# A change to a kernel

A Trainium2 kernel in raw Bass. Each change is traced through the code before it is run; then its result is given, and at the end why.

## The inputs

From the reference program:

~~~python
D_MODEL = 2048
BATCH = 1
SEQ = 256
DEPTH = 1
MIX_WIDTH = D_MODEL
DIFF_WIDTH = MIX_WIDTH // 2
MLA_WIDTH = MIX_WIDTH - DIFF_WIDTH
DIFF_HEAD_DIM = 64
DIFF_V_DIM = 2 * DIFF_HEAD_DIM
DIFF_HEADS = DIFF_WIDTH // DIFF_V_DIM
DIFF_ROT_DIM = DIFF_HEAD_DIM // 4
ROPE_THETA = 500000.0
LAMBDA_INIT_STD = 0.1
MLA_V_DIM = 128
MLA_HEADS = MLA_WIDTH // MLA_V_DIM
MLA_NOPE_DIM = 128
MLA_ROPE_DIM = 64
MLA_ROPE_THETA = 10000.0
Q_LORA_RANK = D_MODEL // 4
KV_LORA_RANK = D_MODEL // 8
D_FF = 4 * D_MODEL
Q_BLOCK = 128
NORM_EPS = 1e-6
N_MOD = 6
DIFF_Q_COLS = DIFF_HEADS * 2 * DIFF_HEAD_DIM
DIFF_K_COLS = DIFF_HEADS * 2 * DIFF_HEAD_DIM
DIFF_V_COLS = DIFF_HEADS * DIFF_V_DIM
IN_COLS = DIFF_Q_COLS + DIFF_K_COLS + DIFF_V_COLS + Q_LORA_RANK + KV_LORA_RANK + MLA_ROPE_DIM
HEAD_DIM = 128
MOBA_HEADS = 8
MOBA_BLOCK = 256
MOBA_TOPK = 3
DSA_HEADS = 8
IDX_HEADS = 16
IDX_DIM = 64
DSA_TOPK_MAX = 256
D_FF_2 = 4 * D_MODEL
ROPE_THETA_2 = 10000.0
Q_CHUNK = 32
RMS_EPS = 1e-6
def setup_inputs(seed=0):
    out = dict(first_inputs(seed))
    for name, value in second_inputs(seed + 1).items():
        if name != "x":
            out[name + "_2"] = value
    return out
def setup_inputs(seed=0):
    import zlib
    import numpy as np
    out = dict(_drawn_inputs(seed))
    spreads = {}
    factors = {'g_norm_mix': 5.476,
     'lambda_q1': 3.966,
     'lambda_k1': 5.527,
     'lambda_q2': 8.0,
     'lambda_k2': 8.0,
     'g_diff_sub': 4.765,
     'g_q_a': 8.0,
     'g_kv_a': 6.742,
     'g_norm_ffn': 2.827,
     'g_pre_mix_2': 2.905,
     'g_post_mix_2': 16.339,
     'g_pre_ffn_2': 49.662,
     'g_post_ffn_2': 89.151}
    for name, (base, spread) in spreads.items():
        noise = np.random.default_rng([zlib.crc32(name.encode()), seed]).standard_normal(out[name].shape)
        drawn = base * np.exp(spread * noise) if base else spread * noise
        out[name] = __import__('jax').numpy.asarray(drawn.astype(out[name].dtype))
    for name, factor in factors.items():
        out[name] = (out[name] * factor).astype(out[name].dtype)
    return out
~~~

## The kernel

This version passes the check below. Parts that the changes do not touch are left out, as marked.

~~~python
from contextlib import ExitStack
import numpy as np
import concourse.bass as bass
from concourse import mybir
ALU = mybir.AluOpType
ACT = mybir.ActivationFunctionType
AX = mybir.AxisListType
F32 = mybir.dt.float32
F32R = mybir.dt.float32r
I32 = mybir.dt.int32
P = 128
D = 2048
S = 256
QT = S // P
KT = D // P
# ... lines 16 to 24 left out
TOPK = S // 4
IDX_SCALE = IDX_DIM ** -0.5 * IDX_HEADS ** -0.5
NEG = -1e30
NEG_INDEX = -3e38
TAKEN = -3.4e38
# ... lines 30 to 33 left out
FULL, HALF = KT // CK, KT // CK // 2
# ... lines 35 to 45 left out
    first, chunk, group = {}, 0, 0
    for name, groups, chunks in phases:
        first[name] = (chunk, group)
        chunk, group = chunk + chunks, group + groups
    first["end"] = (chunk, group)
    return first
def constants():
# ... lines 53 to 72 left out
    causal = np.where(later, np.float32(NEG), np.float32(0))
# ... lines 74 to 97 left out
def build(nc, A, out, at):
# ... lines 99 to 108 left out
    with ctx:
# ... lines 110 to 119 left out
        cross = sb("cross", [P, 4, S])
# ... lines 121 to 128 left out
        tables = sb("tables", [P, 4, S])
        wi = sb("wi", [P, QT, IDX_HEADS])
        top8 = sb("top8", [P, QT, 8])
        work = sb("work", [P, 7, 4 * S])
        with nc.sbuf_tensor("proj", [P, 56, S], F32) as proj:
# ... lines 134 to 136 left out
        ps = ctx.enter_context(nc.psum_tensor("ps", [P, 8, 512], F32))
# ... lines 138 to 163 left out
        MQ, MK, MV, SQ, SK, SV, QI = 0, 8, 16, 24, 32, 40, 48
# ... lines 165 to 177 left out
        ada_used, acc_cleared, seg_reduced, mod_ready = (sem(n) for n in ("ada_used", "acc_cleared", "seg_reduced", "mod_ready"))
# ... lines 179 to 191 left out
        p_turned, pT_ready, pv_done, o_stored = (sem(n) for n in ("p_turned", "pT_ready", "pv_done", "o_stored"))
# ... lines 193 to 202 left out
        KINDS = {"diff": (0, 4), "mla": (4, 2), "moba": (6, 2), "dsa": (8, 2)}
# ... lines 204 to 223 left out
        def _(sp):
# ... lines 225 to 296 left out
            groups(first["v2a"][0], 0, w, 4 * NC, FULL)
            loop("qk2b", w, 6 * NC, 2)
            groups(first["v2b"][0], 0, w, 10 * NC, FULL)
# ... lines 300 to 305 left out
            loop("moba", tiled["w_moba_out_2"], 0, 2, HALF)
            loop("dsa", tiled["w_dsa_out_2"], 0, 2, HALF)
# ... lines 308 to 316 left out
        def _(pool):
            step = [0]
# ... lines 319 to 329 left out
            def link(ins):
                step[0] += 1
                ins.then_inc(pool_step, 1)
                pool.wait_ge(pool_step, step[0])
# ... lines 334 to 341 left out
            for k, inv in enumerate(("inv_m", "inv_d")):
                link(nc.gpsimd.tensor_scalar(ang[0], pos, const(inv), None, ALU.mult))
                for s, lead in enumerate((0.25, 0.0)):
# ... lines 345 to 356 left out
                    pool.wait_ge(pool_step, step[0])
# ... lines 358 to 361 left out
        def _(act):
# ... lines 363 to 369 left out
            def group(n, g, per=FULL, d=0, dg=0, kind="plain", up=0, dup=0, tile=None):
                for c in range(per):
                    split_chunk(n + c + SPLIT, d)
                if kind == "up":
                    act.wait_ge(acts_ready, split0["ffn" if up < 4 * QUARTERS else "preffn"] + 4)
                    act.wait_ge(squared, up + 1 + dup)
                    nc.scalar.activation(f_acts[:, tile, 0:S], cross[:, :, :], ACT.Copy).then_inc(ff_hi, 1)
                if kind == "gate":
                    act.wait_ge(weights_used, n + per + d)
                    act.wait_ge(group_out, g + dg)
                    nc.scalar.activation(cross[:, :, :], out_banks(g), ACT.Exp, scale=-1.0).then_inc(gate_exp, 1)
# ... lines 381 to 404 left out
            def norm_split(name, tile0=0, shift=None):
                tiles, p0 = norm_tiles[name], split0[name]
                for q in range(-(-tiles // 4)):
                    a, b = 4 * q, min(4 * q + 4, tiles)
                    act.wait_ge(normed, p0 + q + 1)
                    if shift is None:
                        nc.scalar.activation(acts[:, tile0 + a:tile0 + b, 0:S], norm_tmp[:, a:b, :], ACT.Copy).then_inc(n_hi, 1)
# ... lines 412 to 430 left out
            nc.scalar.activation(tables[:, :, :], tables[:, :, :], ACT.Sin).then_inc(sin_ready, 1)
# ... lines 432 to 434 left out
            act.wait_ge(mod_ready, 2)
            norm_split("mix", shift=0)
            for phase, groups in (("qk1", 4), ("v1", 2), ("qlat", 1), ("kvlat", 1)):
                n0, g0 = first[phase]
# ... lines 439 to 456 left out
            def attention(kind, q0, v0):
                it0, its = KINDS[kind]
                per = 2 if kind == "diff" else 4
                with act.Fori(it0 + 1, it0 + 1 + its) as step:
                    i = step - (it0 + 1)
                    act.wait_ge(group_out, first["out1" if kind in ("diff", "mla") else "gates"][1])
                    nc.scalar.activation(v_st[:, :, 0:per * P], vtok(v0)[:, :, bass.ds(i * (per * P), per * P)], ACT.Copy)\
                        .then_inc(staged, 1)
                    for t in range(QT):
                        s = ps[:, 2 * t:2 * t + 2, :].rearrange("p b (j n) -> p (b j) n", n=S)
                        if kind in ("moba", "dsa"):
                            s = scores[t]
                        act.wait_ge(neg_max, i * 2 + (2 * it0 + t + 1))
                        for j in range(4):
                            last = nc.scalar.activation(scores[t][:, j, :], s[:, j, :], ACT.Exp, bias=small[:, t, 1, j:j + 1],
                                                        scale=SCALE[kind], accum_out=small[:, t, 2, j:j + 1])
                        last.then_inc(exp_done, 1)
                    for t in range(QT):
                        act.wait_ge(p_turned, i * 2 + (2 * it0 + t + 1))
                        nc.scalar.activation(pT[:, :, 0:per, t * P:(t + 1) * P],
                                             ps[:, 4 + 2 * t:6 + 2 * t, :].rearrange("p k (j n) -> p k j n", n=P)[:, :, 0:per, :],
                                             ACT.Copy).then_inc(pT_ready, 1)
                    act.wait_ge(group_out, first["out1" if kind in ("diff", "mla") else "gates"][1])
                    act.wait_ge(pv_done, step)
                    nc.scalar.activation(proj[:, bass.ds(i * per + q0, per), :],
                                         ps[:, 4:4 + per // 2, :].rearrange("p b (j n) -> p (b j) n", n=S), ACT.Copy).then_inc(o_stored, 1)
            act.wait_ge(mod_ready, 4)
            attention("diff", DQ, DV)
            act.wait_ge(o_stored, 4)
            for h in range(2):
                nc.scalar.activation(work[:, h, :], proj[:, DQ + 4 * h:DQ + 4 * h + 4, :], ACT.Square).then_inc(dn_sq, 1)
            root(head_root, head_mean)
            for h in range(2):
                act.wait_ge(dn_normed, h + 1)
                nc.scalar.activation(acts[:, 4 * h:4 * h + 4, 0:S], work[:, 4 + h, :].rearrange("p (j n) -> p j n", n=S), ACT.Copy).then_inc(dn_hi, 1)
            act.wait_ge(o_split, 1)
            attention("mla", QN, VM)
            def split_o(tile, src, m):
                act.wait_ge(o_stored, m)
# ... lines 496 to 500 left out
            act.wait_ge(mod_ready, 5)
            norm_split("ffn", shift=3)
            def feed_forward(phase, up0, name, src):
                n0, g0 = first[phase]
                def up_groups(n, g, k, dn, dg, dk):
                    with act.Fori(0, 2) as i:
                        for u in range(2):
                            group(n + FULL * u, g + u, FULL, dn + i * (2 * FULL), dg + i * 2, kind="up", up=k + u, dup=dk + i * 2,
                                  tile=bass.ds(i * 8 + 4 * u, 4))
                with act.Fori(0, QUARTERS - 1) as q:
                    up_groups(n0, g0, up0, q * (8 * FULL), q * 8, q * 4)
                    with act.Fori(0, 2) as i:
# ... lines 513 to 516 left out
                squared_groups(phase, name, src, 8 * e + 4)
# ... lines 518 to 523 left out
            act.wait_ge(mod_ready, 9)
            norm_split("premix", shift=6)
            loop("qk2a", 2)
            n0, g0 = first["v2a"]
            for u in range(2):
                group(n0 + FULL * u, g0 + u)
            loop("qk2b", 2)
            for phase, groups in (("v2b", 2), ("qi2", 2), ("ki2", 1)):
                n0, g0 = first[phase]
# ... lines 533 to 546 stand in the diff
            split_o(0, proj[:, MQ:MQ + 8, :], 8)
            split_o(8, proj[:, SQ:SQ + 8, :], 10)
            loop("moba", 2, HALF)
            loop("dsa", 2, HALF)
# ... lines 551 to 559 left out
            act.wait_ge(mod_ready, 11)
# ... lines 561 to 568 left out
        def _(dve):
            links = [0]
            V = nc.vector
            def link(ins):
                links[0] += 1
                ins.then_inc(dve_link, 1)
                dve.wait_ge(dve_link, links[0])
# ... lines 576 to 581 left out
            def start_ada(u, n, d=None):
                acc = ada_acc(n // KT)
                if d is None:
                    col, d = silu[:, n:n + 1], 0
                else:
                    col = silu[:, bass.ds(d * START + n % KT, 1)]
# ... lines 588 to 590 left out
                V.scalar_tensor_tensor(acc, start_ring[u], col, acc, ALU.mult, ALU.add).then_inc(ada_used, ADA)
            def ada(u, n, place, d=0, dcol=None):
                col = n % KT + KT * (n // KT >= N_MOD)
                col = silu[:, bass.ds((d if dcol is None else dcol) + col, 1)]
                part = work[:, bass.ds(place + u, 1), :]
                dve.wait_ge(ada_landed[u], 16 * (n - 2 * KT + 1) + d * 16)
                dve.wait_ge(ada_used, ADA * (n - 1) + u + 1 + d * ADA)
                V.scalar_tensor_tensor(part, ada_ring[u][:, :].unsqueeze(1), col, part, ALU.mult, ALU.add).then_inc(ada_used, 1)
            def clear(k, acc, reduced=0):
                if reduced:
                    dve.wait_ge(seg_reduced, reduced)
                V.memset(ada_acc(acc), 0.0).then_inc(acc_cleared, 1)
                dve.wait_ge(acc_cleared, k + 1)
            def finish(seg):
                dve.wait_ge(seg_reduced, seg + 1)
                b = VEC["b_ada"] + seg * KT
                V.tensor_tensor(mods[:, seg * KT:(seg + 1) * KT], ps[:, 5 + seg % 3, 0:KT], vecs[:, b:b + KT], ALU.add).then_inc(mod_ready, 1)
            def group(n, g, per=FULL, d=0, dg=0, tiles=4, adas=(), out=None, middle=None):
                halves = ADA * len(adas)
                for c in range(per):
                    split_chunk(n + c + SPLIT, d)
                    for h in range(c * halves // per, (c + 1) * halves // per):
                        ada(h % ADA, *adas[h // ADA])
                    if middle is not None and c == MIDDLE:
                        middle()
                dve.wait_ge(weights_used, n + per + d)
                out(out_banks(g, tiles))
            def plain(dst):
                def run(left):
                    V.tensor_copy(dst, left).then_inc(group_out, 1)
                return run
# ... lines 622 to 625 left out
            def residual(tiles, gate):
                def run(left):
                    for j, tile in enumerate(tiles):
                        last = V.scalar_tensor_tensor(xT[:, tile, :], left[:, j, :], mod(gate, tile), xT[:, tile, :], ALU.mult, ALU.add)
                    last.then_inc(group_out, 1)
                return run
            def up(tile, k, dk):
                def run(left):
                    V.tensor_scalar(cross[:, :, :], left, 0.0, None, ALU.max).then_inc(relued, 1)
                    dve.wait_ge(relued, k + 1 + dk)
                    V.tensor_tensor(cross[:, :, :], cross[:, :, :], left, ALU.mult).then_inc(squared, 1)
                    dve.wait_ge(ff_hi, k + 1 + dk)
                    V.tensor_tensor(f_acts[:, tile, S:2 * S], cross[:, :, :], f_acts[:, tile, 0:S].bitcast(F32), ALU.subtract)\
                        .then_inc(group_out, 1)
                return run
            def down(tile):
                def run(left):
                    V.tensor_tensor(y[:, tile, :], y[:, tile, :], left, ALU.add).then_inc(group_out, 1)
                return run
            def gates(tile, k, dk):
                def run(left):
                    dve.wait_ge(gate_exp, k + 1 + dk)
                    V.tensor_scalar(cross[:, :, :], cross[:, :, :], 1.0, None, ALU.add).then_inc(gate_plus, 1)
                    dve.wait_ge(gate_plus, k + 1 + dk)
                    V.reciprocal(proj[:, tile, :], cross[:, :, :]).then_inc(group_out, 1)
                return run
# ... lines 652 to 655 left out
            def add_gated(tile, other, k, dk):
                def run(left):
                    dve.wait_ge(group_out, first["dsa"][1] + k + dk)
                    V.tensor_tensor(cross[:, :, :], proj[:, other, :], left, ALU.mult).then_inc(gated, 1)
                    dve.wait_ge(gated, k + 1 + dk)
                    V.tensor_tensor(proj[:, tile, :], proj[:, tile, :], cross[:, :, :], ALU.add).then_inc(group_out, 1)
                return run
            def loop(phase, pairs, out, per=FULL, n_ada=0, m0=0, place=0):
                n0, g0 = first[phase]
                with dve.Fori(0, pairs) as i:
                    for u in range(2):
                        adas = [(m0 + u * n_ada + k, place, i * (2 * n_ada), i * (2 * n_ada)) for k in range(n_ada)]
# ... lines 668 to 670 left out
            def add_squares(name, q):
                dve.wait_ge(sq_ready, piece0[name] + q + 1)
                if q:
                    dve.wait_ge(sq_added, adds0[name] + q - 1) if adds0[name] + q > 1 else None
                    V.tensor_tensor(sq_sum, sq_sum, sq_piece[q % 2][:, :, :], ALU.add).then_inc(sq_added, 1)
            def total(name, q):
                dve.wait_ge(sq_added, adds0[name] + q - 1)
                dve.wait_ge(sq_ready, piece0[name] + q + 1)
                V.tensor_tensor(sq_sum, sq_sum, sq_piece[q % 2][:, :, :], ALU.add).then_inc(sq_added, 1)
# ... lines 680 to 683 left out
            def inverse_root(total, share, dst, mean, tmp):
                roots[0] += 1
                V.tensor_scalar(mean, total, share, EPS, ALU.mult, ALU.add).then_inc(mean_ready, 1)
# ... lines 687 to 692 left out
            def norm_split(name, src, scale, shift, tile0=0):
                tiles, p0 = norm_tiles[name], split0[name]
                pieces = [(4 * q, min(4 * q + 4, tiles)) for q in range(-(-tiles // 4))]
                def low(q):
# ... lines 697 to 701 left out
                    else:
                        for t in range(a, b):
                            last = V.scalar_tensor_tensor(acts[:, tile0 + t, S:2 * S], norm_tmp[:, t, :], shift(t),
                                                          acts[:, tile0 + t, 0:S].bitcast(F32), ALU.add, ALU.subtract)
# ... lines 706 to 715 left out
            def scale_cols(k, g, seg):
                link(V.scalar_tensor_tensor(cols[:, k, :], mods[:, seg * KT:(seg + 1) * KT], 1.0, vecs[:, VEC[g]:VEC[g] + KT],
                                            ALU.add, ALU.mult))
                return lambda t: cols[:, k, t:t + 1]
            cos_m, sin_m, cos_d, sin_d = (tables[:, k, :] for k in range(4))
            cos128, sin128, cos64, sin64 = (const(n) for n in ("cos128", "sin128", "cos64", "sin64"))
            ropes = [0]
            def rope(x, cos, sin):
# ... lines 724 to 727 left out
                V.tensor_tensor(cross[:, 0:n, :], rot, spread(sin, n), ALU.mult).then_inc(rope_step, 1)
                V.tensor_tensor(x, x, spread(cos, n), ALU.mult).then_inc(rope_step, 1)
                dve.wait_ge(rope_step, 2 * k + 2)
                V.tensor_tensor(x, x, cross[:, 0:n, :], ALU.add).then_inc(roped, 1)
# ... lines 732 to 737 left out
            link(V.tensor_tensor(lam_work[0:1, 0:128].rearrange("p (a n) -> p a n", a=2), lr[:, :, 0, :], lr[:, :, 1, :], ALU.mult))
            V.tensor_reduce(lam_work[0:1, 128:130], lam_work[0:1, 0:128].rearrange("p (a n) -> p a n", a=2), AX.X, ALU.add).then_inc(lam_exp_in, 1)
            dve.wait_ge(silu_exp, 1)
            dve.wait_ge(vecs_ready, 1)
            link(V.tensor_scalar(silu[:, 0:2 * KT], silu[:, 0:2 * KT], 1.0, None, ALU.add))
            link(V.reciprocal(silu[:, 0:2 * KT], silu[:, 0:2 * KT]))
            link(V.tensor_tensor(silu[:, 0:2 * KT], silu[:, 0:2 * KT], vecs[:, VEC["c"]:VEC["c"] + 2 * KT], ALU.mult))
            link(V.tensor_copy(silu[:, 2 * KT:3 * KT], silu[:, KT:2 * KT]))
            dve.wait_ge(lam_exp, 1)
            link(V.tensor_tensor(lam_work[0:1, 132:133], lam_work[0:1, 131:132], lam_work[0:1, 130:131], ALU.subtract))
            V.tensor_scalar(lam_work[0:1, 133:134], lam_work[0:1, 132:133], -LAMBDA_INIT, None, ALU.add).then_inc(lam_row, 1)
# ... lines 749 to 752 left out
            for s in range(2):
                clear(s, s)
            for u in range(START):
                start_ada(u, u)
            for s in range(2):
                with dve.Fori(0, KT // START - (s == 0)) as i:
                    for u in range(START):
                        start_ada(u, KT * s + START * (s == 0) + u, i)
                if s == 0:
# ... lines 762 to 764 left out
                    finish(0)
            clear(2, 0, 1)
            for n in range(SPLIT):
                split_chunk(n)
            finish(1)
            dve.wait_ge(mod_ready, 2)
            norm_split("mix", xT, scale_cols(0, "g_norm_mix", 1), lambda t: mod(0, t))
            clear(3, 1, 2)
            dve.wait_ge(sin_ready, 1)
            for g in range(4):
                group(FULL * g, g, adas=[(2 * KT + 4 * g + k, 0, 0) for k in range(4)], out=plain(proj[:, DQ + 4 * g:DQ + 4 * g + 4, :]),
# ... lines 776 to 778 left out
            for u in range(2):
                group(n0 + FULL * u, g0 + u, adas=[(m + 4 * u + k, 2, 0) for k in range(4)], out=values(vtok(DV)[:, :, u * NC:(u + 1) * NC]),
                      middle=None if u else lambda: rope(proj[:, DK + 4:DK + 8, :], cos_d, sin_d))
            group(*first["qlat"], adas=[(m + 8 + k, 2, 0) for k in range(4)], out=plain(proj[:, QL:QL + 4, :]))
# ... lines 783 to 785 left out
            group(*first["kvlat"], adas=[(m + 12 + k, 2, 0) for k in range(4)], tiles=3, out=kv_latent)
# ... lines 787 to 790 left out
            for s in (2, 3):
                finish(s)
# ... lines 793 to 798 left out
            n0, g0 = first["kvb"]
            rope(proj[:, KPE:KPE + 1, :], cos_m, sin_m)
            for u in range(2):
                if u == 1:
# ... lines 803 to 815 stand in the diff
                        s = ps[:, 2 * t:2 * t + 2, :].rearrange("p b (j n) -> p (b j) n", n=S)
                        dve.wait_ge(scored, it + at_t)
                        if mask is not None:
                            V.tensor_tensor(scores[t], s, spread(mask[t], 4), ALU.add).then_inc(masked, 1)
                            dve.wait_ge(masked, it + (at_t - 2 * KINDS["moba"][0]))
                            s = scores[t]
# ... lines 822 to 827 stand in the diff
                        V.reciprocal(small[:, t, 0, :], small[:, t, 2, :]).then_inc(inv_sum, 1)
                        if kind != "diff":
                            dve.wait_ge(inv_sum, it + (at_t + 2 * KINDS["mla"][0]))
                            for j in range(4):
                                last = V.tensor_scalar(scores[t][:, j, :], scores[t][:, j, :], small[:, t, 0, j:j + 1], None, ALU.mult)
                            last.then_inc(probs_ready, 1)
                        else:
                            dve.wait_ge(inv_sum, i * 4 + (2 * t + 1))
                            V.tensor_scalar(small[:, t, 3, :], small[:, t, 0, :], neg_lam[:, 0:1], None, ALU.mult).then_inc(inv_sum, 1)
                            dve.wait_ge(inv_sum, i * 4 + (2 * t + 2))
                            for j in (2, 3):
                                last = V.tensor_scalar(scores[t][:, j, :], scores[t][:, j, :], small[:, t, 3, j:j + 1], None, ALU.mult)
                            last.then_inc(second_scaled, 1)
                            dve.wait_ge(second_scaled, i * 2 + (t + 1))
                            for j in (0, 1):
# ... lines 843 to 848 stand in the diff
            dve.wait_ge(dn_sum, 1)
            inverse_root(ps[:, 0, 0:HEADS * QT], 1.0 / P, head_root, head_mean, head_tmp)
            for h in range(2):
                n = HEADS * QT // 2
                V.tensor_tensor(work[:, 2 + h, :].rearrange("p (c n) -> p c n", n=P), ident.unsqueeze(1).to_broadcast([P, n, P]),
                                head_root[:, h * n:(h + 1) * n].unsqueeze(2).to_broadcast([P, n, P]), ALU.mult).then_inc(dn_diagonal, 1)
            link(V.tensor_scalar(gain[:, :], vec("g_diff_sub", 0), 1.0 - LAMBDA_INIT, None, ALU.mult))
            for h in range(2):
                dve.wait_ge(dn_spread, h + 1)
                V.scalar_tensor_tensor(work[:, 4 + h, :], proj[:, DQ + 4 * h:DQ + 4 * h + 4, :].rearrange("p j n -> p (j n)"), gain[:, 0:1],
                                       ps[:, 1 + 2 * h:3 + 2 * h, :].rearrange("p b n -> p (b n)"), ALU.mult, ALU.mult).then_inc(dn_normed, 1)
            for h in range(2):
                dve.wait_ge(dn_hi, h + 1)
                last = V.tensor_tensor(acts[:, 4 * h:4 * h + 4, S:2 * S], work[:, 4 + h, :].rearrange("p (j n) -> p j n", n=S),
# ... lines 863 to 865 left out
            attention("mla", QN, QR)
# ... lines 867 to 872 left out
            clear(4, 0)
            n0, g0 = first["out1"]
            for q in range(4):
                group(n0 + FULL * q, g0 + q, adas=[(4 * KT + 4 * q + k, 0, 0) for k in range(4)], out=residual(range(4 * q, 4 * q + 4), 2))
# ... lines 877 to 880 left out
            finish(4)
            dve.wait_ge(mod_ready, 5)
            norm_split("ffn", xT, scale_cols(1, "g_norm_ffn", 4), lambda t: mod(3, t))
            def up_groups(n, g, k, dn=0, dg=0, dk=0, adas=lambda i, u: ()):
                with dve.Fori(0, 2) as i:
                    for u in range(2):
                        group(n + FULL * u, g + u, FULL, dn + i * (2 * FULL), dg + i * 2, adas=adas(i, u),
                              out=up(bass.ds(i * 8 + 4 * u, 4), k + u, dk + i * 2))
            def down_groups(n, g, dn, dg, adas):
                with dve.Fori(0, 2) as i:
                    for u in range(2):
                        group(n + FULL * u, g + u, FULL, dn + i * (2 * FULL), dg + i * 2, adas=adas(i, u), out=down(bass.ds(i * 8 + 4 * u, 4)))
            def squared_groups(phase, name, g1, adas, out):
                n0, g0 = first[phase]
                for q in range(4):
                    group(n0 + FULL * (g1 + q), g0 + g1 + q, adas=adas(q), out=out(q))
# ... lines 897 to 900 left out
            link(V.memset(y[:, :, :], 0.0))
            for s in (5, 6, 7):
                clear(s, s - 5, 5)
            n0, g0 = first["ff1"]
            with dve.Fori(0, QUARTERS - 1) as q:
# ... lines 906 to 909 left out
            finish(5)
            clear(8, 0, 6)
            e = QUARTERS - 1
            up_groups(n0 + 8 * FULL * e, g0 + 8 * e, 4 * e, adas=lambda i, u: [(8 * KT + 2 * u + k, 0, i * 4) for k in range(2)])
            def last_down(q):
                def run(left):
                    tile = slice(4 * q, 4 * q + 4)
                    V.tensor_tensor(y[:, tile, :], y[:, tile, :], left, ALU.add).then_inc(y_summed, 1)
                    dve.wait_ge(y_summed, q + 1)
                    for t in range(4 * q, 4 * q + 4):
                        last = V.scalar_tensor_tensor(xT[:, t, :], y[:, t, :], mod(5, t), xT[:, t, :], ALU.mult, ALU.add)
                    last.then_inc(group_out, 1)
                return run
            dve.wait_ge(mod_ready, 6)
# ... lines 924 to 933 left out
            for s in (6, 7, 8):
                finish(s)
            dve.wait_ge(mod_ready, 9)
            scale = scale_cols(2, "g_pre_mix_2", 7)
# ... lines 938 to 954 stand in the diff
                      middle=(lambda: rope(proj[:, QI:QI + 4, :], cos64, sin64)) if u else None)
            n0, g0 = first["ki2"]
            def index_keys(left):
                V.tensor_copy(tables[:, 3, :], left[:, 0, :])
                V.tensor_scalar(tables[0:IDX_HEADS, 2, :], left[0:IDX_HEADS, 2, :], IDX_SCALE, None, ALU.mult).then_inc(group_out, 1)
            group(n0, g0, tiles=3, out=index_keys, middle=lambda: rope(proj[:, QI + 4:QI + 8, :], cos64, sin64))
            rope(tables[:, 3:4, :], cos64, sin64)
            dve.wait_ge(wi_turned, 1)
            V.tensor_copy(wi[:, :, :], ps[:, 7, 0:QT * IDX_HEADS].rearrange("p (t h) -> p t h", t=QT)).then_inc(wi_copied, 1)
# ... lines 964 to 973 stand in the diff
                t, h0 = b // 4, 4 * (b % 4)
                dve.wait_ge(ix_relu, b + 1)
                for j in range(4):
                    h = h0 + PLACE[j]
                    if b + j > 0:
                        dve.wait_ge(ix_summed, 4 * b + j)
# ... lines 980 to 1008 stand in the diff
            dve.wait_ge(group_out, first["dsa"][1])
            loop("dsa", 2, lambda i, u: add_gated(bass.ds(i * 8 + (GA + 4 * u), 4), bass.ds(i * 8 + (GB + 4 * u), 4), u, i * 2), HALF,
                 1, 10 * KT + 4, 4)
# ... lines 1012 to 1015 left out
            squared_groups("o2", "post", 0, lambda q: [(10 * KT + 8 + 2 * q + k, 4, 0) for k in range(2)],
                           lambda q: plain(y[:, 4 * q:4 * q + 4, :]))
            def post(name, g, seg, k, after=lambda q: None):
                link(V.tensor_tensor(cols[:, k, :], mods[:, seg * KT:(seg + 1) * KT], vecs[:, VEC[g]:VEC[g] + KT], ALU.mult))
                root(name)
                for q in range(4):
                    tile = slice(4 * q, 4 * q + 4)
                    for t in range(4 * q, 4 * q + 4):
                        last = V.scalar_tensor_tensor(y[:, t, :], y[:, t, :], cols[:, k, t:t + 1], rstd, ALU.mult, ALU.mult)
                    link(last)
                    V.tensor_tensor(xT[:, tile, :], xT[:, tile, :], y[:, tile, :], ALU.add).then_inc(x_updated, 1)
# ... lines 1027 to 1034 stand in the diff
            norm_split("preffn", xT, scale, lambda t: mod(9, t))
            dve.wait_ge(acts_ready, split0["preffn"] + 4)
            link(V.memset(y[:, :, :], 0.0))
            clear(11, 0, 11)
            n0, g0 = first["ff2"]
            with dve.Fori(0, QUARTERS - 1) as q:
# ... lines 1041 to 1044 left out
            finish(11)
            dve.wait_ge(mod_ready, 12)
            post("postffn", "g_post_ffn_2", 11, 5)
        @block.tensor
        def _(pe):
# ... lines 1050 to 1057 left out
            def group(n, g, per=FULL, d=0, dg=0, src=acts, tile0=0, width=NC, places=(0, 1, 2, 3), fresh=None, middle=None):
                free(g, dg)
                out = out_banks(g)
                for c in range(per):
                    slot = (n + c) % SPLIT
                    if fresh and CK * c in fresh:
                        pe.wait_ge(*fresh[CK * c])
                    pe.wait_ge(lo_ready, n + c + 1 + d)
                    h = hi[slot][:, 0:CK * width].rearrange("p (t n) -> p t n", n=width)
                    l = lo[slot][:, 0:CK * width].rearrange("p (t n) -> p t n", n=width)
                    for t in range(CK):
                        k = CK * c + t
                        for j, at in enumerate(places):
                            js = slice(j * P, min((j + 1) * P, width))
                            last = product(h[:, t, js], l[:, t, js], src[:, tile0 + k, :], out[0:js.stop - js.start, at, :],
                                           k == 0 and at % 2 == 0, k == CK * per - 1 and (at % 2 == 1 or at + 1 not in places))
                    last.then_inc(weights_used, 1)
                    if middle is not None and c == MIDDLE:
                        middle()
# ... lines 1077 to 1085 left out
            def value_group(n, g, middle=None):
                free(g)
                for c in range(FULL):
# ... lines 1089 to 1096 left out
                    if middle is not None and c == MIDDLE:
                        middle()
            def loop(phase, pairs, per=FULL, tile0=0, fresh=None):
                n0, g0 = first[phase]
                with pe.Fori(0, pairs) as i:
                    for u in range(2):
                        group(n0 + u * per, g0 + u, per, i * (2 * per), i * 2, tile0=tile0, fresh=fresh if u == 0 else None)
# ... lines 1104 to 1114 left out
            def reduce_segment(seg, acc):
                pe.wait_ge(ada_used, ADA * KT * (seg + 1))
                if seg >= 3:
                    pe.wait_ge(mod_ready, seg - 2)
                for t in range(KT):
                    last = M(ps[:, 5 + seg % 3, t:t + 1], ada_acc(acc)[:, t * P:(t + 1) * P], ones[:, 0:1], start=True, stop=True)
                last.then_inc(seg_reduced, 1)
# ... lines 1122 to 1192 left out
            def attention(kind, q0, k0):
                it0, its = KINDS[kind]
                per = 2 if kind == "diff" else 4
                with pe.Fori(0, its) as i:
                    pe.wait_ge(q_staged, i + (it0 + 1))
                    for t in range(QT):
                        for j in range(4):
                            o = ps[:, 2 * t + j % 2, (j // 2) * S:(j // 2 + 1) * S]
                            qs = slice(t * P, (t + 1) * P)
                            if kind == "diff":
                                r = slice(DIFF_DH * (j % 2), DIFF_DH * (j % 2 + 1))
                                last = M(o, q_st[r, j // 2, qs], second_st[r, j // 2, :], start=True, stop=True)
                            elif kind == "mla":
                                r = slice(MLA_ROPE * (j % 2), MLA_ROPE * (j % 2 + 1))
                                M(o, q_st[:, j, qs], proj[:, bass.ds(i * 4 + (k0 + j), 1), :], start=True, stop=False)
                                last = M(o, second_st[r, j // 2, qs], proj[r, KPE, :], start=False, stop=True)
                            else:
                                last = M(o, q_st[:, j, qs], proj[:, bass.ds(i * 4 + (k0 + j), 1), :], start=True, stop=True)
                        last.then_inc(scored, 1)
                    for t in range(QT):
                        pe.wait_ge(probs_ready, i * 2 + (2 * it0 + t + 1))
                        for kt in range(QT):
                            for j in range(per):
                                m = j if kind == "diff" else PLACE[j]
                                last = nc.tensor.transpose(ps[:, 4 + 2 * t + kt, j * P:(j + 1) * P], scores[t][:, m, kt * P:(kt + 1) * P], ident)
                        last.then_inc(p_turned, 1)
                    pe.wait_ge(pT_ready, i * 2 + (2 * it0 + 2))
                    pe.wait_ge(staged, i + (it0 + 1))
                    for j in range(per):
                        for kt in range(QT):
                            last = M(ps[:, 4 + j // 2, (j % 2) * S:(j % 2 + 1) * S], v_st[:, kt, j * P:(j + 1) * P], pT[:, kt, j, :],
                                     start=(kt == 0), stop=(kt == QT - 1))
                    last.then_inc(pv_done, 1)
                    pe.wait_ge(o_stored, i + (it0 + 1))
            attention("diff", DQ, DK)
            for h in range(2):
                pe.wait_ge(dn_sq, h + 1)
                for c in range(HEADS * QT // 2):
                    at = h * HEADS * QT // 2 + c
                    last = M(ps[:, 0, at:at + 1], work[:, h, c * P:(c + 1) * P], ones[:, 0:1], start=True, stop=True)
            last.then_inc(dn_sum, 1)
            for h in range(2):
                pe.wait_ge(dn_diagonal, h + 1)
                for b in range(2):
                    last = M(ps[:, 1 + 2 * h + b, :], ones, work[:, 2 + h, b * 512:(b + 1) * 512], start=True, stop=True)
                last.then_inc(dn_spread, 1)
            attention("mla", QN, KN)
            loop("out1", 2, fresh={0: (o_split, 1), 8: (o_split, 2), 12: (o_split, 3)})
            spread_sum("ffn")
            reduce_segment(4, 0)
            def quarter(n0, g0, dq, fresh=None, last=False):
                with pe.Fori(0, 2) as i:
                    for u in range(2):
                        group(n0 + FULL * u, g0 + u, FULL, dq * (8 * FULL) + i * (2 * FULL), dq * 8 + i * 2, fresh=fresh if u == 0 else None)
                with pe.Fori(0, 2) as i:
# ... lines 1248 to 1250 left out
            def feed_forward(phase, name):
                n0, g0 = first[phase]
                with pe.Fori(0, QUARTERS - 1) as q:
                    quarter(n0, g0, q, normed_pieces(name))
                if phase == "ff1":
                    reduce_segment(5, 0)
# ... lines 1257 to 1260 left out
            for s, acc in ((6, 1), (7, 2), (8, 0)):
                reduce_segment(s, acc)
            spread_sum("premix")
            def rotated_groups(phase, phase_v, q0, fresh=None):
                n0, g0 = first[phase]
                for g in range(4):
                    group(n0 + FULL * g, g0 + g, fresh=fresh if g == 0 else None,
                          middle=g and (lambda: turn("turn128", proj[:, q0 + 4 * g - 4:q0 + 4 * g, :], g0 + g - 1)) or None)
                n1, g1 = first[phase_v]
                for u in range(2):
                    value_group(n1 + FULL * u, g1 + u, None if u else lambda: turn("turn128", proj[:, q0 + 12:q0 + 16, :], g1 - 1))
            rotated_groups("qk2a", "v2a", MQ, normed_pieces("premix"))
            rotated_groups("qk2b", "v2b", SQ)
            n0, g0 = first["qi2"]
            for u in range(2):
                group(n0 + FULL * u, g0 + u, middle=(lambda: turn("turn64", proj[:, QI:QI + 4, :], g0)) if u else None)
# ... lines 1277 to 1289 stand in the diff
                    pe.wait_ge(ix_relu, b - 3)
                for j in range(4):
                    h = h0 + j
                    r = slice(IDX_DIM * (h % 2), IDX_DIM * (h % 2 + 1))
                    last = M(ps[:, 2 * (b % 4) + j % 2, (j // 2) * S:(j // 2 + 1) * S], proj[r, QI + h // 2, t * P:(t + 1) * P], tables[r, 3, :],
# ... lines 1295 to 1300 stand in the diff
            loop("moba", 2, HALF, fresh={0: (o_split, 4), 4: (o_split, 5)})
# ... lines 1302 to 1309 stand in the diff
            reduce_segment(11, 0)
            for q in range(4):
                pe.wait_ge(x_updated, 8 + q + 1)
                for t in range(QT):
# ... lines 1314 to 1320 left out
def kernel(**inputs):
# ... lines 1322 to 1328 left out
    for name, a in given.items():
        arrays[f"in_{name}"] = a
        aps[name] = nc.dram_tensor(f"in_{name}", a.shape, mybir.dt.from_np(a.dtype), kind="ExternalInput").ap()
    out = nc.dram_tensor("out", (1, S, D), F32, kind="ExternalOutput").ap()
# ... lines 1333 to 1335 left out
~~~

## The check

Each version is built for the chip and then run in the instruction-level simulator with its race detector on. The run must end, and the outputs must be finite and agree with the reference within bounds. A version can fail by a data race, a semaphore race, a deadlock, NaN or inf, wrong values, a read of memory that it has not written, or a refusal by the build. The simulator fills memory that was never written with NaN and refuses most reads of bytes that still belong to an earlier tile.

## Change 1, to the kernel above

~~~diff
--- before.py
+++ after.py
@@ -533,14 +533,14 @@
                 for u in range(groups):
                     group(n0 + FULL * u, g0 + u)
             act.wait_ge(group_out, first["gates"][1])
-            act.wait_ge(mod_ready, 9)
-            attention("moba", MQ, MV)
+            act.wait_ge(mod_ready, 10)
             for b in range(8):
                 act.wait_ge(ix_scored, b + 1)
                 if b >= 2:
                     act.wait_ge(ix_summed, 4 * b - 4)
                 nc.scalar.activation([q_st, second_st][b % 2], ps[:, 2 * (b % 4):2 * (b % 4) + 2, :].rearrange("p b (j n) -> p (b j) n", n=S),
                                      ACT.Relu).then_inc(ix_relu, 1)
+            attention("moba", MQ, MV)
             attention("dsa", SQ, SV)
             loop("gates", 4, kind="gate")
             act.wait_ge(weights_used, first["moba"][0])
@@ -803,13 +803,15 @@
                     rope(proj[:, QR:QR + 4, :], cos_m, sin_m)
                 group(n0 + 2 * u, g0 + 2 * u, 2, out=plain(proj[:, KN + 4 * u:KN + 4 * u + 4, :]))
                 values(vtok(VM)[:, :, u * NC:(u + 1) * NC])(out_banks(g0 + 2 * u + 1))
-            def attention(kind, q0, second0=None, mask=None):
+            def attention(kind, q0, second0=None, mask=None, between=None):
                 it0, its = KINDS[kind]
                 per = 2 if kind == "diff" else 4
-                with dve.Fori(0, its) as i:
+                def step(i):
                     if second0 is not None:
                         V.tensor_copy(second_st[:, 0:2, :], proj[:, bass.ds(i * 2 + second0, 2), :])
                     V.tensor_copy(q_st[:, 0:per, :], proj[:, bass.ds(i * per + q0, per), :]).then_inc(q_staged, 1)
+                    if between is not None:
+                        between()
                     it = i * 2
                     for t in range(QT):
                         at_t = 2 * it0 + t + 1
@@ -822,6 +824,8 @@
                         V.tensor_reduce(small[:, t, 0, :], s, AX.X, ALU.max).then_inc(row_max, 1)
                         dve.wait_ge(row_max, it + at_t)
                         V.tensor_scalar(small[:, t, 1, :], small[:, t, 0, :], -SCALE[kind], None, ALU.mult).then_inc(neg_max, 1)
+                    if between is not None:
+                        between()
                     for t in range(QT):
                         at_t = 2 * it0 + t + 1
                         dve.wait_ge(exp_done, it + at_t)
@@ -843,6 +847,12 @@
                                 last = V.scalar_tensor_tensor(scores[t][:, j, :], scores[t][:, j, :], small[:, t, 0, j:j + 1],
                                                               scores[t][:, j + 2, :], ALU.mult, ALU.add)
                             last.then_inc(probs_ready, 1)
+                if between is not None:
+                    for i in range(its):
+                        step(i)
+                else:
+                    with dve.Fori(0, its) as i:
+                        step(i)
             dve.wait_ge(lam_ready, 1)
             dve.wait_ge(group_out, first["out1"][1])
             attention("diff", DQ, DK)
@@ -938,17 +948,19 @@
             root("premix")
             norm_split("premix", xT, scale, lambda t: mod(6, t))
             dve.wait_ge(acts_ready, split0["premix"] + 4)
-            def rotated_groups(phase, phase_v, q0, v0):
+            def rotated_groups(phase, phase_v, q0, v0, m0):
                 n0, g0 = first[phase]
                 for g in range(4):
-                    group(n0 + FULL * g, g0 + g, out=plain(proj[:, q0 + 4 * g:q0 + 4 * g + 4, :]),
+                    group(n0 + FULL * g, g0 + g, out=plain(proj[:, q0 + 4 * g:q0 + 4 * g + 4, :]), adas=[(m0 + g, 0)],
                           middle=g and (lambda: rope(proj[:, q0 + 4 * g - 4:q0 + 4 * g, :], cos128, sin128)) or None)
                 n0, g0 = first[phase_v]
                 for u in range(2):
                     group(n0 + FULL * u, g0 + u, out=values(vtok(v0)[:, :, u * NC:(u + 1) * NC]),
+                          adas=[(m0 + 4 + 2 * u + k, 0) for k in range(2)],
                           middle=None if u else lambda: rope(proj[:, q0 + 12:q0 + 16, :], cos128, sin128))
-            rotated_groups("qk2a", "v2a", MQ, MV)
-            rotated_groups("qk2b", "v2b", SQ, SV)
+            clear(9, 0, 9)
+            rotated_groups("qk2a", "v2a", MQ, MV, 9 * KT)
+            rotated_groups("qk2b", "v2b", SQ, SV, 9 * KT + KT // 2)
             n0, g0 = first["qi2"]
             for u in range(2):
                 group(n0 + FULL * u, g0 + u, out=plain(proj[:, QI + 4 * u:QI + 4 * u + 4, :]),
@@ -964,10 +976,9 @@
             dve.wait_ge(wi_copied, 1)
             dve.wait_ge(group_out, first["gates"][1])
             causal = [const("causal")[:, t * S:(t + 1) * S] for t in range(QT)]
-            dve.wait_ge(mod_ready, 9)
-            attention("moba", MQ, mask=causal)
-            index = [work[:, 5, t * S:(t + 1) * S] for t in range(QT)]
-            dve.wait_ge(o_stored, KINDS["dsa"][0])
+            finish(9)
+            dve.wait_ge(mod_ready, 10)
+            index = [tables[:, t, :] for t in range(QT)]
             for t in range(QT):
                 link(V.tensor_scalar(index[t], causal[t], NEG_INDEX / NEG, None, ALU.mult))
             for b in range(8):
@@ -980,29 +991,28 @@
                     V.scalar_tensor_tensor(index[t], [q_st, second_st][b % 2][:, j, :], wi[:, t, h:h + 1], index[t],
                                            ALU.mult, ALU.add).then_inc(ix_summed, 1)
             dve.wait_ge(ix_summed, 32)
-            for _ in range(TOPK // 8):
-                for t in range(QT):
-                    last = V.max(top8[:, t, :], index[t])
-                link(last)
-                for t in range(QT):
-                    last = V.match_replace(index[t], top8[:, t, :], index[t], TAKEN)
-                link(last)
-            chosen = [cross[:, 2 + t, :] for t in range(QT)]
+            def largest():
+                for _ in range(TOPK // 8 // (2 * KINDS["moba"][1])):
+                    for t in range(QT):
+                        last = V.max(top8[:, t, :], index[t])
+                    link(last)
+                    for t in range(QT):
+                        last = V.match_replace(index[t], top8[:, t, :], index[t], TAKEN)
+                    link(last)
+            attention("moba", MQ, mask=causal, between=largest)
             for t in range(QT):
                 link(V.tensor_scalar(index[t], index[t], TAKEN_BELOW, -NEG, ALU.is_lt, ALU.mult))
-                link(V.scalar_tensor_tensor(tables[:, t, :], index[t], NEG, causal[t], ALU.add, ALU.add))
-            attention("dsa", SQ, mask=[tables[:, t, :] for t in range(QT)])
+                link(V.scalar_tensor_tensor(index[t], index[t], NEG, causal[t], ALU.add, ALU.add))
+            attention("dsa", SQ, mask=index)
             dve.wait_ge(o_stored, 10)
-            clear(9, 0, 9)
-            clear(10, 2, 9)
+            clear(10, 2, 10)
             dve.wait_ge(group_out, first["gates"][1])
             n0, g0 = first["gates"]
             for half, tile0 in enumerate((GA, GB)):
                 with dve.Fori(0, 2) as i:
                     for u in range(2):
                         v = 4 * half + u
-                        group(n0 + v * FULL, g0 + v, FULL, i * (2 * FULL), i * 2, out=gates(bass.ds(i * 8 + (tile0 + 4 * u), 4), v, i * 2),
-                              adas=[(9 * KT + 2 * v + k, 0, i * 4, i * 4) for k in range(2)])
+                        group(n0 + v * FULL, g0 + v, FULL, i * (2 * FULL), i * 2, out=gates(bass.ds(i * 8 + (tile0 + 4 * u), 4), v, i * 2))
             split_o(0, proj[:, MQ:MQ + 8, :], 2)
             split_o(8, proj[:, SQ:SQ + 8, :], 4)
             loop("moba", 2, lambda i, u: times_gate(bass.ds(i * 8 + (GA + 4 * u), 4)), HALF, 1, 10 * KT, 4)
@@ -1027,8 +1037,7 @@
                     after(q)
             post("post", "g_post_mix_2", 8, 3, lambda q: add_squares("preffn", q - 1) if q > 0 else None)
             total("preffn", 3)
-            for s in (9, 10):
-                finish(s)
+            finish(10)
             dve.wait_ge(mod_ready, 11)
             scale = scale_cols(4, "g_pre_ffn_2", 10)
             root("preffn")
@@ -1277,13 +1286,12 @@
             n0, g0 = first["ki2"]
             group(n0, g0, width=P + IDX_HEADS, places=(0, 2), middle=lambda: turn("turn64", proj[:, QI + 4:QI + 8, :], g0 - 1))
             turn("turn64", tables[:, 3:4, :], g0)
+            reduce_segment(9, 0)
             for t in range(QT):
                 last = nc.tensor.transpose(ps[:, 7, t * IDX_HEADS:(t + 1) * IDX_HEADS], tables[0:IDX_HEADS, 2, t * P:(t + 1) * P],
                                            ident[0:IDX_HEADS, 0:IDX_HEADS])
             last.then_inc(wi_turned, 1)
             pe.wait_ge(wi_copied, 1)
-            attention("moba", MQ, MK)
-            pe.wait_ge(o_stored, 8)
             for b in range(8):
                 t, h0 = b // 4, 4 * (b % 4)
                 if b >= 4:
@@ -1295,6 +1303,7 @@
                              start=True, stop=True)
                 last.then_inc(ix_scored, 1)
             pe.wait_ge(ix_relu, 8)
+            attention("moba", MQ, MK)
             attention("dsa", SQ, SK)
             pe.wait_ge(o_stored, 10)
             loop("gates", 4)
@@ -1302,8 +1311,7 @@
             loop("dsa", 2, HALF, 8, fresh={0: (o_split, 6), 4: (o_split, 7)})
             loop("o2", 2, fresh={4 * q: (o_split, 8 + q) for q in range(4)})
             spread_sum("post")
-            for s, acc in ((9, 0), (10, 2)):
-                reduce_segment(s, acc)
+            reduce_segment(10, 2)
             spread_sum("preffn")
             feed_forward("ff2", "preffn")
             spread_sum("postffn")
~~~

### Trace

1. The diff, hunk by hunk.
 - ScalarE: the wait on `mod_ready` goes 9 to 10; the eight Relu steps on `q_st`/`second_st` now precede `attention("moba")`.
 - VectorE `attention`: gains `between`, called after the q copy and after both `neg_max` steps; the loop becomes Python-unrolled when `between` is given.
 - VectorE `rotated_groups`: `adas=[(m0 + g, 0)]` and two more per value group; `clear(9, 0, 9)` moves ahead.
 - VectorE index part: `finish(9)` moves here; `index` becomes `tables[:, t, :]`; top-k is spread over moba; the dsa mask is `index`.
 - VectorE tail: `clear(10, 2, 10)`; gates lose their adas; only `finish(10)` remains.
 - TensorE: `reduce_segment(9, 0)` before `wi_turned`; the index matmuls precede moba; only `reduce_segment(10, 2)` remains later.

2. Ada order. Segment 9 needs columns 9*KT to 9*KT+15, that is 144 to 159. `rotated_groups(..., 9 * KT)`: g = 0..3 gives 144..147, then value groups give m0+4+2u+k = 148..151. The second call has m0 = 152: 152..155, 156..159. Sixteen columns in ascending order, matching `ada_landed` 16*(n-2KT+1) and `ada_used` ADA*(n-1)+u+1. The old gates columns were the same sixteen, so moba's 10*KT follows at the same count.

3. The group's inner arithmetic. `halves = ADA * len(adas)`; one ada over `per` FULL chunks covers h = 0..ADA-1 exactly once, and `h // ADA` = 0. For two adas, h reaches 2*ADA-1. The tuple `(m0 + g, 0)` fills n and place; d defaults to 0, dcol None. `col = n % KT + KT * (n // KT >= N_MOD)`: n//KT = 9 ≥ 6, so columns 16..31. In the old loop d = i*4 was also the dcol. Part is `work[:, place+u]`, u<ADA, place 0. The Trainium skill does not define ADA; place values 0, 2, 4 suggest two slots per accumulator.

4. Who else uses `work[:, 0:2]` from clear(9) through reduce 9? `work` has 7 slots; `index` used slot 5. `clear(9, 0, 9)` waits `seg_reduced` 9, so segment 8 in accumulator 0 is reduced. `scores[t]` is defined on unseen lines; [P,4,S] is one 1024-float work slot. Does scores alias work 0 or 1? The dsa and moba attention write scores after `reduce_segment(9)`, and `finish(9)` waits `seg_reduced` 10 on VectorE before them. ScalarE writes Exp into scores only after `neg_max`. Closed either way. During rotated groups, `rope` writes `cross`, and norm temporaries precede. The `premix` low reads of norm_tmp are followed by `acts_ready` and its wait. Split rings sit in unseen storage, but the previous feed-forward also ran adas into slot 0 (segments 5 and 8) alongside groups.

5. `reduce_segment(9, 0)` on TensorE: waits `ada_used` ADA*160, and `mod_ready` ≥ 7. It writes bank 5 + 0 = 5, columns 0..15. Is bank 5 free? Before it stand the ki2 group and `turn("turn64", tables[:, 3:4, :], g0)`. Groups use out_banks(g); probably four tiles in two banks, alternating with g. Old `reduce_segment` calls stood after `spread_sum`, or after groups for 2 and 3. Which banks the groups use is in left-out lines. `ps[:, 7]` holds the wi transpose and `5 + seg % 3` covers 5..7, so banks 5..7 are reserved outside group banks or turn banks, as a guess from the printed lines. `finish` for 9 reads bank 5 before any moba PV write? Index matmuls follow: b%4 = 2 writes banks 4 and 5: `ps[:, 2 * (b % 4) + j % 2, ...]`.

6. So does index matmul b=2, which writes bank 5, wait for `finish(9)` reading bank 5? TensorE: `reduce_segment(9)`, transpose with `wi_turned`, `wait_ge(wi_copied, 1)`, then b = 0,1,2. VectorE: `V.tensor_copy(wi...)` increments `wi_copied`, then `dve.wait_ge(wi_copied,1)`, then `dve.wait_ge(group_out, first["gates"][1])`, const views, then `finish(9)`. The finish read comes after the `wi_copied` increment. TensorE b=2 needs only, for b<4, the printed `if b >= 4: pe.wait_ge(ix_relu, b - 3)`. Nothing there waits on `mod_ready` 10.

7. Could something indirect order them? TensorE b=0 (banks 0,1), b=1 (banks 2,3), b=2 (banks 4,5) run back to back after `wi_copied`. ScalarE waits `mod_ready` 10 before its Relus, but that delays only `ix_relu`, which gates b ≥ 4. So b=2's write of bank 5, columns 0..511, is unordered with `finish(9)`'s read of `ps[:, 5, 0:KT]`. TensorE j=1 for b=2 writes columns 0..255 of bank 5, covering 0..15.

8. Are there unseen lines that could order it? Diff hunk at 1277 prints from `pe.wait_ge(wi_copied, 1)` through `if b >= 4:`, and the rest is in the kernel at 1290 on; only the `ix_scored` increment follows. The whole TensorE stretch is visible. `wi_copied` increments before finish in VectorE program order. In the old kernel the index matmuls followed moba with no reduction near, so this is new.

9. Remaining places. `index` in `tables[:, 0:2]`: cos_m/sin_m are last used in the mla ropes; `tables[:, 3]` is keys and `tables[0:IDX_HEADS, 2]` is weights, disjoint. `largest` runs TOPK//8 = 8 over 2*2 calls = 2 rounds, four calls, 8 rounds in all. It leaves `q_st` alone. Moba's q copy into `q_st` follows `dve.wait_ge(ix_summed, 32)`, so all index reads are done. TensorE's moba scoring waits `ix_relu` 8, so Relu reads of banks 0..7 are done; it also waits for `q_staged`. ScalarE's v_st and Exp order are unchanged.

10. Values and counters. `link` inside `step` is Python-unrolled, so links count correctly. In dsa, q copy over moba's `q_st` comes after PE scored waits. The removed `dve.wait_ge(o_stored, KINDS["dsa"][0])` guarded slot 5, no longer used by `index`. `mod_ready` 10 then `finish(10)` gives 11, matching waits.

11. Weighing: the unordered pair is TensorE's index matmul b=2 into bank 5 against VectorE's `finish(9)` read of bank 5. The Trainium skill's PSUM page says two engines on one bank and quadrant must be kept apart by semaphores. Overwritten values would also corrupt segment 9, but the missing order is met first. The forecast is a data race reported in bank 5.

Verdict before the run: it fails with a data race (chance of passing: 7 in 100).

### Result

The version failed with a data race.

~~~text
PsumBankConflict: PSUM bank conflict (core 0): PE WRITE(ps) and the earlier DVE READ(ps) both use PSUM bank 5, partitions 0-31, and nothing orders them: the earlier instruction is DVE instruction #1277 and engine PE is only synchronized with DVE instructions through #1276.
Prior Instruction I-7254 : DVE TensorTensor wait:S[seg_reduced]>=10 out=[dt.float32@mods_set+144:[[192, 128], [1, 16]]] in=[dt.float32@ps_set+2560:[[4096, 128], [1, 16]], dt.float32@vecs_set+295:[[343, 128], [1, 16]]] op=AluOpType.add  update:S[mod_ready]++1
Current Instruction I-15689 :  PE Matmult out=[dt.float32@ps_set+2560:[[4096, 128], [1, 256]]] in=[dt.float32@tables_set+66304:[[1024, 64], [1, 256]], dt.float32@proj_set+930816:[[14336, 64], [1, 128]]] start_tensor_calc=True stop_tensor_calc=True tile_size=(64, 128) tile_position=(64, 0) 
~~~

## Trying a fix

Step 6 found it. DVE instruction #1277 is `finish(9)`, reading 16 words at `ps_set+2560`, bank 5; PE's index matmul at b = 2, j = 1 writes 256 there. `wi_copied` orders PE only through #1276, so PE also needs `mod_ready` at 10.

~~~diff
--- before.py
+++ after.py
@@ -1293,4 +1293,5 @@
             last.then_inc(wi_turned, 1)
             pe.wait_ge(wi_copied, 1)
+            pe.wait_ge(mod_ready, 10)
             for b in range(8):
                 t, h0 = b // 4, 4 * (b % 4)
~~~

`finish(9)` raises `mod_ready` to 10 as its read completes, so every index matmul follows it. No cycle arises: `finish(9)` needs `seg_reduced` 10, which TensorE raises before this wait. The next increment, from `finish(10)`, needs a later reduction and so is ordered after the wait. The remaining risk is a fault hidden behind the first, in the left-out buffer aliases or the moved ada work; the counts recounted from printed lines agree. Chance of passing: 87 in 100.

The patched version passed the check.

The run passes, so the race on bank 5 is gone and no second fault shows in the simulator; the patched version was not run on a chip. The patch cures the fault by waiting for the increment attached to the read. It gives up some overlap: the scoring at b = 0 and 1 writes banks 0 to 3 and now waits too. Every hunk of the change stays, none tested alone.

## Why change 1 failed

The PSUM page of the Trainium skill supplies the rule: different engines must be semaphore-guarded per bank and quadrant. Before the change the reduction of segment 9 stood after `spread_sum("post")`, far behind the index scoring, so its result was not in the bank while that scoring wrote there.

The missing order is real on a chip too: an overlap raises a collision error and can spoil the read, and a late read takes scores for segment 9. How often the timing on a chip would expose it was not measured.

The trace in hindsight. The forecast was right, and by the real cause. Steps 6 and 7 decided it, and they hold. One side remark in step 5 is too narrow: it says the old `reduce_segment` calls stood after `spread_sum`, or after groups for 2 and 3, but `reduce_segment(5, 0)` follows the `quarter` groups in `feed_forward`. The verdict does not rest on it. Step 5 rested on left-out lines for the group and turn banks: "so banks 5..7 are reserved outside group banks or turn banks" was a guess, and wrong for the turn banks: a four-tile turn writes banks 4 and 5. Step 4 leaned on unseen storage for the split rings and scores, and step 10 on it for what the removed `o_stored` wait had guarded. Those doubts, and the moved `index` and `largest`, are settled for the simulator by the patched version, which keeps them unchanged; for the chip, not run.

To carry over. When a PSUM reduction is moved ahead of other matmuls, list the banks that the following TensorE code writes before its first useful wait, and check that some wait there covers the VectorE read of the result, not merely an earlier VectorE instruction.
